# A change to a kernel

A Trainium2 kernel in raw Bass. Each change is traced through the code before it is run; then its result is given, and at the end why.

## The inputs

From the reference program:

~~~python
D_MODEL = 1024
BATCH = 1
SEQ = 256
DEPTH = 2
CTX_LEN = 256
GRID_W = 64
CONV_DIM = 512
CONV_K = 31
NA_HEADS = 8
HEAD_DIM = 64
NA_DIM = NA_HEADS * HEAD_DIM
NA_KH_MAX = 8
NA_KW = 16
ROPE_THETA = 10000.0
FFN_DIM = 2816
FFN_CONV_K = 3
N_BRANCH = 2
EPS = 1e-6
GLU_END = 2 * CONV_DIM
QKV_END = GLU_END + 3 * NA_DIM
IN_DIM = QKV_END + N_BRANCH * D_MODEL
N_META = 16
A_HEAD_DIM = 64
A_W = D_MODEL // 2
A_HEADS = A_W // A_HEAD_DIM
IDX_HEADS = 8
IDX_DIM = 64
TOPK_MAX = 256
B_HEAD_DIM = 64
B_HALF = B_HEAD_DIM // 2
B_W = D_MODEL // 4
B_HEADS = B_W // B_HEAD_DIM
C_HEAD_DIM = 64
C_W = D_MODEL // 4
C_HEADS = C_W // C_HEAD_DIM
RET_CHUNK = 128
ROPE_BASE = 10000.0
REL_BUCKETS = 32
REL_MAX_DIST = 128
D_FF = 4 * D_MODEL
Q_BLOCK = 128
IN_SIZES = (A_W, A_W, A_W, IDX_HEADS * IDX_DIM, IDX_DIM, IDX_HEADS, B_W, B_W, B_W, C_W, C_W, C_W, C_W)
IN_COLS = sum(IN_SIZES)
_first_inputs = second_inputs
_narrow_inputs = second_inputs
_drawn_inputs = setup_inputs
def setup_inputs(seed=0):
    out = dict(first_inputs(seed))
    for name, value in second_inputs(seed + 1).items():
        if name != "x":
            out[name + "_2"] = value
    return out
def setup_inputs(seed=0):
    import zlib
    import numpy as np
    out = dict(_drawn_inputs(seed))
    spreads = {}
    factors = {'na_rpb': 4.416, 'diff_lambda_2': 3.727}
    for name, (base, spread) in spreads.items():
        noise = np.random.default_rng([zlib.crc32(name.encode()), seed]).standard_normal(out[name].shape)
        drawn = base * np.exp(spread * noise) if base else spread * noise
        out[name] = jnp.asarray(drawn.astype(out[name].dtype))
    for name, factor in factors.items():
        out[name] = (out[name] * factor).astype(out[name].dtype)
    return out
~~~

## The kernel

This version passes the check below. Parts that the changes do not touch are left out, as marked.

~~~python
import math
from contextlib import ExitStack
import concourse.bass as bass
import numpy as np
from concourse import mybir
F32 = mybir.dt.float32
F32R = mybir.dt.float32r
ALU = mybir.AluOpType
ACT = mybir.ActivationFunctionType
AXX = mybir.AxisListType.X
P = 128
D = 1024
DC = D // P
SEQ = 256
CTX = 256
DEPTH = 2
# ... lines 17 to 19 left out
GRID_W = 64
CONV_C = 512 // P
TAPS = 31
HALO = TAPS // 2
HEADS = 8
HD = 64
QC = HEADS * HD // P
FF_C = 2816 // P
RPB_PAD = 128
T_BOTH = SEQ + CTX
META = 16
T2 = SEQ + META
TOPK = 64
A_HEADS = 8
IDX_HEADS = 8
B_HEADS = 4
C_HEADS = 4
FF2_C = 4 * D // P
N1, N2, N0 = META + P, T2, META
S1, S2, S0 = 0, N1, N1 + N2
S_ALL = N1 + N2 + N0
VLEN = 544
SLAB = 8 * P
RING = 4
LO_PIECES = 2
ADA_UNIT = 4
ADA_GROUP = 4
ADA_UNITS = DEPTH * 6 * D // 512
ADA_GROUPS = ADA_UNITS // ADA_GROUP
GLU_SLABS = 2 * CONV_C
QKV_V_SLABS = 4
L1_SLABS = GLU_SLABS + 2 * QC + QKV_V_SLABS + 2 * DC + DC + DC + 2 * FF_C + FF_C
L2_FRONT = 23
L2_SLABS = L2_FRONT + 8 + DC + FF2_C + FF2_C
N_SLABS = DEPTH * (L1_SLABS + L2_SLABS)
# ... lines 55 to 67 left out
TAB = {}
# ... lines 69 to 73 left out
    TAB[_name] = (_n, _n + _w)
# ... lines 75 to 78 left out
def build(nc, A, out, marks):
# ... lines 80 to 93 left out
    def done(name, key, by=1):
        s = sem(GROUP.get(name, name))
        counts[GROUP.get(name, name)] += by
        assert (name, key) not in seen, (name, key)
        seen[name, key] = counts[GROUP.get(name, name)]
        return s, by
    def again(name, n):
        counts[name] += n
    def after(name, key, plus=0):
        at_ = SAME.get(name, name)
        return sem(GROUP.get(at_, at_)), marks.get((name, key), 1) + plus
    with ctx:
        top = [16512]
        def at(name, shape, dt, offset):
            t = nc.alloc_sbuf_tensor_at(name, [P, *shape], dt, offset=offset)
            return t[(slice(None),) * (len(shape) + 1)]
# ... lines 110 to 136 left out
        work = top[0]
# ... lines 138 to 149 left out
        ada_part = at("ada_part", [2, 512], F32, work + 4096)
        p2 = at("p2", [3, S_ALL], F32, work)
        pt0 = at("pt0", [2, T2], F32, work + 5184)
        pt1 = at("pt1", [2, 384], F32, work + 7360)
        relu2 = at("relu2", [2, N1 + N2], F32, work + 5184)
        x_at = top[0]
        X = sb("X", [DC, T_BOTH])
        h_at = top[0]
# ... lines 158 to 161 left out
        g_at = top[0]
        gates = sb("gates", [2 * DC, T_BOTH])
        ada_raw = at("ada_raw", [ADA_GROUP * ADA_UNIT, SLAB], F32, g_at)
        ffa = at("ffa", [FF_C, T_BOTH], F32, g_at)
        fa_hi = at("fa_hi", [FF_C, SEQ], F32R, g_at)
        fa_lo = at("fa_lo", [FF_C, SEQ], F32R, g_at + FF_C * SEQ * 4)
        q_at = top[0]
        qT = sb("qT", [QC, T_BOTH])
        kT = sb("kT", [QC, T_BOTH])
        at_hi = at("at_hi", [QC, T_BOTH], F32R, q_at)
        at_lo = at("at_lo", [QC, T_BOTH], F32R, q_at + QC * T_BOTH * 4)
        V = sb("V", [4, 512])
        up_at = top[0]
        upad = sb("upad", [CONV_C, 2, SEQ + 2 * HALO])
        cv_at = top[0]
        cv = sb("cv", [CONV_C, T_BOTH])
# ... lines 178 to 184 stand in the diff
        o = h_at
        u_hi = at("u_hi", [DC, T2], F32R, o)
        u_lo = at("u_lo", [DC, T2], F32R, o + DC * T2 * 4)
        H = at("H", [DC, T2], F32, o + 2 * DC * T2 * 4)
        decay0 = at("decay0", [4, T2], F32, o + 3 * DC * T2 * 4)
        assert 3 * DC * T2 * 4 + 4 * T2 * 4 <= 2 * DC * T_BOTH * 4
        tab2 = at("tab2", [2 * T2 + N1 + N2 + 4 * 384], F32, x_at)
        cos2, sin2, causal = tab2[:, 0:T2], tab2[:, T2:2 * T2], tab2[:, 2 * T2:2 * T2 + N1 + N2]
        decay1 = tab2[:, 2 * T2 + N1 + N2:].rearrange("p (h n) -> p h n", h=4)
        n_tab2 = 2 * T2 + N1 + N2 + 4 * 384
        score = at("score", [N1 + N2], F32, x_at + n_tab2 * 4)
        nsel = at("nsel", [N1 + N2], F32, x_at + (n_tab2 + N1 + N2) * 4)
        assert n_tab2 + 2 * (N1 + N2) <= DC * T_BOTH
# ... lines 198 to 200 left out
        f2_hi = at("f2_hi", [FF2_C, T2], F32R, o)
        f2_lo = at("f2_lo", [FF2_C, T2], F32R, o + FF2_C * T2 * 4)
# ... lines 203 to 206 left out
        bias2 = at("bias2", [A_HEADS + B_HEADS, S_ALL], F32, o)
        o += (A_HEADS + B_HEADS) * S_ALL * 4
        wi_w = at("wi_w", [2, DC, 8], F32R, o)
        wi_r = at("wi_r", [DC, 8], F32, o + 512)
        lamp = at("lamp", [4 * 32], F32, o + 768)
        assert o + 1280 <= end1, (o, end1)
        assert g_at + 2 * FF2_C * T2 * 4 <= o
# ... lines 214 to 216 left out
        vec = at("vec", [VLEN], F32, cv_at)
        oneh = at("oneh", [2, VLEN], F32, cv_at + VLEN * 4)
        relb = at("relb", [A_HEADS + B_HEADS], F32, cv_at + 3 * VLEN * 4)
        wis, lam = small[:, 32:48], small[:, 96:104]
# ... lines 221 to 223 left out
        by_distance = nc.dram_tensor("bias_by_distance", (A_HEADS + B_HEADS, P, VLEN), F32).ap()
        by_offset = nc.dram_tensor("rpb_by_offset", (DEPTH, HEADS, 7, GRID_W, RPB_PAD), F32).ap()
        def par(layer, name, c=None, plus=0):
# ... lines 227 to 232 left out
        first = {}
# ... lines 234 to 239 left out
        def streams(ap, layer, lo=0, hi=SEQ):
# ... lines 241 to 292 left out
        def tiles2(layer):
            return TILES[0:2] if layer else TILES
        def cols2(layer, key=False):
# ... lines 296 to 303 left out
        def ada_area(u):
            return u if u < ADA_GROUP else u - ADA_GROUP if u < 7 else (u - 7) % 2
        def ada_before(u):
            return None if u < ADA_GROUP else u - ADA_GROUP if u < 7 else u - 3 if u < 9 else u - 2
# ... lines 308 to 312 left out
        def _(sp):
            def load(i, it=None):
                plus = 0 if it is None else it * 8
                if i >= RING:
                    sp.wait_ge(sem("w_lo_ready"), i - RING + 1 + plus)
                src = A["wstream"][i] if it is None else A["wstream"][bass.ds(i + plus, 1)].rearrange("a p n -> (a p) n")
                sp.dma_start(raw[:, i % RING, :], src).then_inc(sem(f"slab_landed{i % RING}"), 16)
            def load_ada(u):
                name, _ = ada_landed(u)
                before = ada_before(u)
                for q in range(ADA_UNIT):
                    if before is not None:
                        sp.wait_ge(sem("ada_slab_read"), ADA_UNIT * before + q + 1)
                    sp.dma_start(ada_raw[:, ADA_UNIT * ada_area(u) + q, :], A["wada"][ADA_UNIT * u + q]).then_inc(sem(name), 16)
            def spread_rows(layer, h):
                off = ((layer * HEADS + h) * 15 + 4) * RPB_PAD
                src = bass.AP(A["rpb"].tensor, off, [[RPB_PAD, 7], [0, GRID_W], [1, RPB_PAD]])
                sp.dma_start(by_offset[layer, h], src).then_inc(*done(f"rpb_rows{layer}", h, 16))
            for u in range(ADA_GROUP - 1):
                load_ada(u)
            load(0)
            load(1)
            load_ada(ADA_GROUP - 1)
            load(2)
            load(3)
            for u in range(ADA_GROUP, ADA_GROUP + 3):
                load_ada(u)
            for i in range(RING, 2 * RING):
                load(i)
            start = 2 * RING
            for u in range(ADA_GROUP + 3, ADA_UNITS):
                load_ada(u)
                load(start)
                if u % 2 and u // 2 - 3 < HEADS:
                    spread_rows(0, u // 2 - 3)
                start += 1
            for h in range(HEADS):
# ... lines 350 to 361 stand in the diff
            for c in range(DC - 4, DC):
                sp.wait_ge(*after(f"stored{c % 4}", c))
        def landed(i):
            return sem(f"slab_landed{i % RING}"), 16 * (i // RING + 1)
        @block.gpsimd
        def _(pool):
# ... lines 368 to 375 left out
            reps = N_SLABS // 8
            with pool.Fori(0, reps) as it:
                for b in range(8):
                    rest(b, it)
            for q in range(reps * 8, N_SLABS):
                rest(q)
        @block.scalar
        def _(act):
# ... lines 384 to 391 left out
            def ahead(i):
                while nxt[0] <= min(i + RING - 1, N_SLABS - 1):
                    round_weights(nxt[0])
                    nxt[0] += 1
            def copy(dst, src, **kw):
                return act.activation(dst, src, ACT.Copy, **kw)
            tb = A["tables"]
            act.dma_start(cst[:, :], tb[:, TAB["ident"][0]:TAB["sel"][1]]).then_inc(*done("const_in", 0, 16))
            act.dma_start(cvec[:, :, :], A["cvec"]).then_inc(*done("const_in", 1, 16))
            act.dma_start(X[:, :, :], A["x_in"]).then_inc(*done("x_in", 0, 16))
            act.dma_start(prm[:, :, :], A["prm1"]).then_inc(*done("prm_in", 0, 16))
            act.dma_start(tab1[:, :], tb[:, TAB["cos1"][0]:TAB["win"][1]]).then_inc(*done("tab1_in", 0, 16))
            act.dma_start(prm2[:, :, :], A["prm2"]).then_inc(*done("const2_in", 0, 16))
            act.dma_start(fin_g[:, :, :], A["fin_g"]).then_inc(*done("const2_in", 1, 16))
            act.wait_ge(*after("const_in", 1))
            act.activation(cth[:, :, :], cvec[:, :, :], ACT.Tanh, scale=0.5).then_inc(*done("c_tanh", 0))
            def ada_copy(g):
                act.wait_ge(sem("ada_slab_read"), ADA_GROUP * ADA_UNIT * (g + 1))
# ... lines 410 to 423 stand in the diff
                for c in range(DC):
                    if slab is not None:
                        ahead(slab + c)
# ... lines 427 to 436 left out
            def norm_round(tag, hi, shift, streams_):
                for c in range(DC):
                    act.wait_ge(*after("normed", (tag, c)))
                    for st, cols in streams_:
                        if shift is None:
                            i = copy(hi[:, c, cols], nb[:, c % 4, cols])
# ... lines 443 to 454 stand in the diff
                def shift(row):
                    return lambda c, st: mod[:, layer, row + c, st:st + 1]
                if layer == 0:
# ... lines 458 to 469 left out
                def attend(kind, n):
                    if kind == "gate":
                        ahead(s + n)
                        act.wait_ge(*after("chunk", (layer, "gate", n)))
                        act.activation(gates[:, n, 0:T], lin[n % 2][:, 0:T], ACT.Tanh, scale=0.5)\
                            .then_inc(*done("gate_out", (layer, n)))
                    elif kind == "Sx":
                        for t in range(2):
                            act.wait_ge(*after("attn_max", (layer, n, t)))
# ... lines 479 to 486 stand in the diff
                            m = 4 * (n % 2) + 2 + t
                            act.activation(p_c[:, t, :], aux[2][:, t * 256:(t + 1) * 256], ACT.Exp, bias=small[:, m:m + 1],
                                           accum_out=small[:, 8 + m:9 + m]).then_inc(*done("attn_exp", (layer, n, 2 + t)))
# ... lines 490 to 516 left out
                for c in range(CONV_C):
                    ahead(s)
                    act.wait_ge(*after("chunk", (layer, "glu_g", c)))
# ... lines 520 to 527 left out
                for c in range(2 * QC):
                    ahead(s)
                    act.wait_ge(*after("chunk", (layer, "qk", c)))
                    Tq = T if c < QC else T_BOTH
                    dst = (qT[:, c, 0:Tq] if c < QC else kT[:, c - QC, 0:Tq])
                    copy(dst, lin[c % 4][:, 0:Tq], scale=HD ** -0.5 if c < QC else 1.0)\
                        .then_inc(*done("qk_out", (layer, c)))
# ... lines 535 to 542 stand in the diff
                attend("Sx", 0)
                for tt in range(4):
                    act.wait_ge(*after("chunk", (layer, "v", tt)))
# ... lines 546 to 552 stand in the diff
                for step in L1_PLAN:
                    attend(*step)
                s += 2 * DC
                act.wait_ge(*after("ln_var", (layer, CONV_C - 1)))
# ... lines 557 to 563 left out
                        copy(cv_hi[:, c - 1, 0:T], nb[:, c - 1, 0:T]).then_inc(*done("conv_hi", (layer, c - 1)))
                for m in range(DC):
                    ahead(s)
                    act.wait_ge(*after("merged", (layer, m)))
# ... lines 568 to 577 stand in the diff
                    plus = 0 if it is None else it * 4
                    act.wait_ge(sem("up_out"), base_up + j + 1 + plus)
                    dst = fa_hi[:, j, :] if it is None else fa_hi[:, bass.ds(j + plus, 1), :].rearrange("p a t -> p (a t)")
                    copy(dst, lin[(2 * b + 1) % 4][:, 0:SEQ]).then_inc(*done("up_hi", (layer, j)))
                def up(j, b, it=None):
                    plus = 0 if it is None else it * 4
                    for w, buf in enumerate((up_a, up_g)):
# ... lines 585 to 591 left out
                        cc = w * FF_C + j
                        wcol, bcol = par(layer, "fdw", 2 * FF_C + cc, plus), par(layer, "fdwb", cc, plus)
# ... lines 594 to 597 left out
                            up_hi(j - 1, (b - 1) % 4, it)
                    act.wait_ge(sem("up_conv"), 2 * (base_up + j + 1) + plus * 2)
                    act.activation(up_t[:, b % 2, 0:T], up_g[:, b % 2, 0:T], ACT.Tanh)\
# ... lines 601 to 614 stand in the diff
                        act.wait_ge(sem("slab_used"), s_down + j - 1 + plus)
                    src = ffa[:, j, 0:T] if it is None else ffa[:, bass.ds(j + plus, 1), 0:T].rearrange("p a t -> p (a t)")
                    if j < 2:
# ... lines 618 to 620 left out
                    copy(dn_hi[:, j % 2, 0:T], src).then_inc(*done("down_hi", (layer, j)))
# ... lines 622 to 625 left out
                        round_weights(nxt[0] + b, it)
                for j in range(2):
                    up(j, j)
# ... lines 629 to 638 stand in the diff
                        up(2 + b, b, it)
                nxt[0] = up_first + 40
                again("up_mid", 4 * 2 * 4)
                again("up_tanh", 4 * 4)
                if layer:
                    again("up_hi", 4 * 4)
                    up_hi(FF_C - 1, 1)
                s += 2 * FF_C
                ahead(s)
                ahead(s + 1)
                if layer == 0:
# ... lines 650 to 652 left out
                    with act.Fori(0, 2) as it:
                        for b in range(8):
                            down(5 + b, b, it)
                    nxt[0] = dn_first + 16
# ... lines 657 to 664 stand in the diff
                            round_weights(dn_first + b, it)
                    nxt[0] = dn_first + 16
                    ahead(s + FF_C - 1)
            def network2(layer):
                s = first["l2", layer]
# ... lines 670 to 687 stand in the diff
                act.wait_ge(*after("lam_sum", (layer, 1)))
                act.activation(lam[:, 2:4], lam[:, 0:2], ACT.Exp).then_inc(*done("lam_exp", layer))
                for step in L2_PLAN:
                    kind, k = step[0:2]
                    if kind == "slab":
                        c = k
                        ahead(s + L2_AT[step])
                        act.wait_ge(*after("chunk", (layer, "p2", c)))
# ... lines 696 to 702 left out
                    elif kind == "vals":
                        ahead(s + L2_AT[step])
                        if step[2] == 3:
                            for tt in range(3):
                                n = P if tt else META
                                act.wait_ge(*after("chunk", (layer, "v2", k, tt)))
                                copy(V2[0:n, tt, k * 512:(k + 1) * 512], lin[(l2_bank(step) + tt) % 4][0:n, :])\
                                    .then_inc(*done("v2_out", (layer, k, tt)))
                    elif kind == "index":
# ... lines 712 to 714 left out
                        act.activation(relu2[:, k % 2, :], aux[k % 2][:, 0:N1 + N2], ACT.Relu)\
                            .then_inc(*done("index_relu", (layer, k)))
                    elif kind == "S" and UNITS[k][0] != "c":
                        act.wait_ge(*after("max2", (layer, k, len(tiles2(layer)) - 1)))
# ... lines 719 to 727 left out
                    elif kind == "T" and UNITS[k][0] != "c" and UNITS[k][0::2] != ("b", 0):
# ... lines 729 to 731 left out
                        copy(pt0[0:META, k % 2, cols2(layer)], aux[k % 2][0:META, cols2(layer)]).then_inc(*done("pt2", (layer, k, 0)))
# ... lines 733 to 742 left out
                    elif kind == "bc_square":
                        act.wait_ge(*after("gate2", (layer, GC + 1)))
                        act.wait_ge(*after("unit_out", (layer, C_HEADS + 2 * B_HEADS - 1)))
# ... lines 746 to 791 left out
                reps = (min(s + FF2_C + RING - 1, N_SLABS) - f2) // 8
# ... lines 793 to 803 left out
        def _(pe):
# ... lines 805 to 810 left out
            def three(o, i, k, a_hi, a_lo, start, stop, col=None):
                s = i % RING
                hi, lo = w_hi[:, s, k * P:(k + 1) * P], w_lo[:, s, k * P:(k + 1) * P]
# ... lines 814 to 816 left out
            def chunk(i, b, T, a_hi, a_lo, key, reader, h_key=None, t0=0):
# ... lines 818 to 876 left out
            def network1(layer):
# ... lines 878 to 966 left out
                def attention_branch(m):
                    weights(s + m)
                    claim(m % 4)
                    if m == 0:
                        pe.wait_ge(*after("attn_lo", (layer, HEADS - 1)))
# ... lines 972 to 997 left out
                if layer == 0:
                    pe.wait_ge(*after("vec_in", 2))
# ... lines 1000 to 1004 left out
                def up(j, b, it=None):
                    plus = 0 if it is None else it * 4
                    for w in range(2):
# ... lines 1008 to 1012 left out
                        else:
                            pe.wait_ge(sem("up_conv"), 2 * (FF_C * layer + j - 2) + w + 1 + plus * 2)
# ... lines 1015 to 1023 left out
                def down(j, ms, it=None):
                    plus = 0 if it is None else it * 8
                    weights(s + j, it)
                    pe.wait_ge(sem("down_lo"), FF_C * layer + j + 1 + plus)
# ... lines 1028 to 1046 left out
                if layer == 0:
# ... lines 1048 to 1058 left out
                    down(FF_C - 1, range(DC)).then_inc(*done("slab_used", s + FF_C - 1))
                else:
                    down_kept(0, range(4, DC))
                    down_kept(1, range(4, DC))
                    pe.wait_ge(*after("up_kept", layer))
# ... lines 1064 to 1070 left out
            def rope(layer, c):
                claim(5)
                src = qT[:, c, 0:SEQ] if c < QC else kT[:, c - QC, 0:SEQ]
                pe.wait_ge(*after("qk_out", (layer, c)))
                pe.matmul(aux[1][:, 0:SEQ], perm1, src, start=True, stop=True).then_inc(*done("rope_turn", (layer, c)))
                readers[5] = ("rope_part", (layer, c))
            def scores_x(layer, h):
                r = slice((h % 2) * HD, (h % 2) * HD + HD)
                c = h // 2
                pe.wait_ge(*after("rope_out", (layer, 2 * QC - 1)))
# ... lines 1081 to 1125 left out
            def network2(layer):
# ... lines 1127 to 1228 left out
                def ff2(j, ms):
# ... lines 1230 to 1257 left out
            def mix2(layer, s, m, ks):
# ... lines 1259 to 1264 left out
                elif m == 0:
                    pe.wait_ge(*after("unit_lo", (layer, A_HEADS - 1)))
# ... lines 1267 to 1333 left out
        def _(dve):
# ... lines 1335 to 1374 left out
            dve.memset(cs[:, :, :], 0.0).then_inc(*done("c_silu_part", 0))
# ... lines 1376 to 1379 left out
            tt(cs[:, :, 0:2], cth[:, :, :], cvec[:, :, :], ALU.mult).then_inc(*done("c_silu", 0))
# ... lines 1381 to 1406 left out
            def network1(layer):
# ... lines 1408 to 1425 left out
                for c in range(CONV_C):
# ... lines 1427 to 1429 left out
                    dve.wait_ge(*after("chunk", (layer, "glu_a", c), ))
# ... lines 1431 to 1436 left out
                def tap(count):
                    for c, t in taps[:count]:
                        n = 2 if layer == 0 else 1
                        src = upad[:, c, 0:n, t:t + SEQ]
                        w = par(layer, "dw", c * TAPS + t)
                        dst = streams(cv[:, c, :], layer)
                        if t == 0:
                            if c == 0:
                                dve.wait_ge(*after("glu_out", (layer, CONV_C - 1)))
                                if layer:
                                    dve.wait_ge(*after("vec_out", 0))
                            ts(dst, src, w, ALU.mult, par(layer, "dwb", c), ALU.add).then_inc(*done("conv_tap", (layer, c, t)))
                        else:
                            dve.wait_ge(*after("conv_tap", (layer, c, t - 1)))
                            stt(dst, src, w, dst, ALU.mult, ALU.add).then_inc(*done("conv_tap", (layer, c, t)))
                    del taps[:count]
                def biased_max(h, units):
                    bh = biash[:, h % 2, :, :]
                    if 0 in units:
                        dve.wait_ge(*after(f"bias_in{h % 2}", (layer, h, 1, 1)))
# ... lines 1457 to 1460 left out
                    for u in units:
# ... lines 1462 to 1470 left out
                        dve.tensor_reduce(small[:, m:m + 1], x, AXX, ALU.max, negate=True).then_inc(*done("attn_max", (layer, h, u)))
# ... lines 1472 to 1486 left out
                for c in range(2 * QC):
                    ada_here(GLU_SLABS + c)
                    src = qT[:, c, 0:SEQ] if c < QC else kT[:, c - QC, 0:SEQ]
                    dve.wait_ge(*after("rope_turn", (layer, c)))
                    tt(nt[:, c % 2, 0:SEQ], aux[1][:, 0:SEQ], sin1, ALU.mult).then_inc(*done("rope_part", (layer, c)))
                    tt(src, src, cos1, ALU.mult).then_inc(*done("rope_cos", (layer, c)))
                    dve.wait_ge(*after("rope_cos", (layer, c)))
                    dve.wait_ge(*after("rope_part", (layer, c)))
                    tt(src, src, nt[:, c % 2, 0:SEQ], ALU.add).then_inc(*done("rope_out", (layer, c)))
# ... lines 1496 to 1544 left out
                for m in range(DC):
                    dve.wait_ge(*after("chunk", (layer, "branch", m)))
                    if m == 0:
                        dve.wait_ge(*after("gate_out", (layer, 2 * DC - 1)))
                    if m:
                        dve.wait_ge(*after("merged", (layer, m - 1)))
# ... lines 1551 to 1555 left out
                    tt(nr[:, m % 2, 0:T], nt[:, 0, 0:T], nt[:, 1, 0:T], ALU.add).then_inc(*done("merged", (layer, m)))
# ... lines 1557 to 1560 left out
                for m in range(DC):
                    dve.wait_ge(*after("chunk", (layer, "mix", m)))
# ... lines 1563 to 1570 left out
                if layer == 0:
                    dve.wait_ge(*after("vec_made", 0))
                    for b, (lo, hi) in enumerate(((0, 512), (512, VLEN))):
                        i = tt(vec[0:12, lo:hi], aux[1 + b][0:12, 0:hi - lo], oneh[0:12, 1, lo:hi], ALU.add)
                        i.then_inc(*(done("vec_ready", 0) if b else done("vec_part", 0)))
# ... lines 1576 to 1602 left out
                def up_rest(j, b, it=None):
                    plus = 0 if it is None else it * 4
                    dve.wait_ge(sem("up_hi"), j + 1 + plus)
                    hi, lo = (x[:, j, :] if it is None else x[:, bass.ds(j + plus, 1), :].rearrange("p a t -> p (a t)")
                              for x in (fa_hi, fa_lo))
                    tt(lo, lin[(2 * b + 1) % 4][:, 0:T], hi.bitcast(F32), ALU.subtract).then_inc(*done("up_split", j))
                def down(j, b, it=None):
                    plus = 0 if it is None else it * 8
                    dve.wait_ge(sem("down_hi"), base + j + 1 + plus)
                    src = ffa[:, j, 0:T] if it is None else ffa[:, bass.ds(j + plus, 1), 0:T].rearrange("p a t -> p (a t)")
# ... lines 1613 to 1625 left out
                if layer == 0:
# ... lines 1627 to 1632 left out
                    down(FF_C - 1, 0)
                else:
                    again("up_split", 16)
                    up_rest(FF_C - 1, 1)
                    seen["up_kept", layer] = counts["up_split"]
                ps = parts(layer)
                tag = (layer + 1, 1) if layer + 1 < DEPTH else ("fin", 1)
                n_norm = T_BOTH if layer + 1 < DEPTH else SEQ
                for m in range(DC):
                    dve.wait_ge(*(after("down_sum", (layer, m)) if m < DC - 1 else after("chunk", (layer, "down"))))
# ... lines 1643 to 1649 left out
            def rope2(layer, c):
                cols = cols2(layer, is_key(c))
                src = pj[:, c, cols]
                dve.wait_ge(*after("rope2_turn", (layer, c)))
                tt(nt[:, c % 2, cols], aux[1][:, cols], sin2[:, cols], ALU.mult).then_inc(*done("rope2_part", (layer, c)))
                tt(src, src, cos2[:, cols], ALU.mult).then_inc(*done("rope2_cos", (layer, c)))
                dve.wait_ge(*after("rope2_part", (layer, c)))
                dve.wait_ge(*after("rope2_cos", (layer, c)))
                tt(src, src, nt[:, c % 2, cols], ALU.add).then_inc(*done("rope2_out", (layer, c)))
            def biased_max(layer, t):
                name, h, _ = UNITS[t]
# ... lines 1661 to 1667 stand in the diff
                tt(s, s, bias2[:, h if name == "a" else A_HEADS + h, 0:n_all], ALU.add).then_inc(*done("biased2", (layer, t)))
                dve.wait_ge(*after("biased2", (layer, t)))
                if name == "a":
                    tt(s[:, 0:N1 + N2], s[:, 0:N1 + N2], nsel[:, :], ALU.add).then_inc(*done("chosen2", (layer, t)))
                    dve.wait_ge(*after("chosen2", (layer, t)))
                for n_, (lo, n) in enumerate(tiles2(layer)):
                    m = 3 * (t % 3) + n_
                    dve.tensor_reduce(small[:, m:m + 1], aux[t % 2][:, lo:lo + n], AXX, ALU.max, negate=True)\
                        .then_inc(*done("max2", (layer, t, n_)))
            def probabilities(layer, t):
                name, h, comp = UNITS[t]
                if name == "c":
                    if layer == 0:
                        dve.wait_ge(*after("tab2_in", 1))
# ... lines 1682 to 1684 left out
                    tt(pt0[0:META, t % 2, cols2(layer)], aux[t % 2][0:META, cols2(layer)], decay0[0:META, h, cols2(layer)], ALU.mult)\
                        .then_inc(*done("pt2c", (layer, t, 0)))
                    tt(pt1[:, t % 2, :], aux[2][:, 0:384], decay1[:, h, :], ALU.mult).then_inc(*done("pt2c", (layer, t, 1)))
                    return
                m = 3 * (t % 3)
                last = len(tiles2(layer)) - 1
# ... lines 1691 to 1693 left out
                if name == "b" and comp:
                    ts(small[:, 18 + m:19 + m + last], small[:, 18 + m:19 + m + last], lam[:, 5:6], ALU.mult).then_inc(*done("recip2b", (layer, t)))
# ... lines 1696 to 1705 left out
            def network2(layer):
                if layer == 0:
                    inverse(rinv[:, 0:SEQ], "norm_root", "norm_rinv", ("fin", 1))
                    dve.wait_ge(*after("const2_in", 1))
                    for c in range(DC):
                        stt(H[:, c, META:T2], X[:, c, 0:SEQ], fin_g[:, 0, c:c + 1], rinv[:, 0:SEQ], ALU.mult, ALU.mult)\
                            .then_inc(*done("fin1", c))
                    dve.wait_ge(*after("meta_in", 0))
# ... lines 1714 to 1717 left out
                dve.wait_ge(*after("lam_in", layer))
                for j in range(2):
                    if j:
                        dve.wait_ge(*after("lam_sum", (layer, 0)))
                    dve.tensor_tensor_reduce(small[:, 64:96], lamp[:, 64 * j:64 * j + 32], lamp[:, 64 * j + 32:64 * j + 64],
                                             1.0, 0.0, ALU.mult, ALU.add, lam[:, j:j + 1])\
                        .then_inc(*done("lam_sum", (layer, j)))
                lam_i = lambda_init(layer)
                dve.wait_ge(*after("lam_exp", layer))
                tt(lam[:, 4:5], lam[:, 3:4], lam[:, 2:3], ALU.subtract).then_inc(*done("lam_part", (layer, 2)))
                dve.wait_ge(*after("lam_part", (layer, 2)))
                ts(lam[:, 5:6], lam[:, 4:5], lam_i, ALU.subtract).then_inc(*done("lam_part", (layer, 3)))
# ... lines 1730 to 1734 left out
                tt(wi_w[:, 1, :, :], wi_r[:, :, :], wi_w[:, 0, :, :].bitcast(F32), ALU.subtract).then_inc(*done("wi_lo", layer))
# ... lines 1736 to 1741 left out
                for step in VECTOR_PLAN:
                    kind, k = step[0:2]
                    if kind == "wi":
                        dve.wait_ge(*after("wi_made", layer))
                        ts(wis, aux[2][:, 0:16], IDX_HEADS ** -0.5 * 64 ** -0.5, ALU.mult).then_inc(*done("wi_out", layer))
                        if layer == 0:
                            dve.wait_ge(*after("tab2_in", 1))
                        dve.wait_ge(*after("wi_out", layer))
                    elif kind == "index":
                        h = k
                        dve.wait_ge(*after("index_relu", (layer, h)))
                        for t, (lo, n) in enumerate(((S1, N1), (S2, N2))):
                            w = wis[:, 8 * t + h:8 * t + h + 1]
                            src = relu2[:, h % 2, lo:lo + n]
# ... lines 1756 to 1762 left out
                        if h == IDX_HEADS - 1:
                            dve.wait_ge(*after("index_sum", (layer, h)))
                            tt(score[:, :], score[:, :], causal, ALU.add).then_inc(*done("top", (layer, 0)))
                            dve.wait_ge(*after("top", (layer, 0)))
                    elif kind == "top":
                        r = k
                        for t, (lo, n) in enumerate(((S1, N1), (S2, N2))):
                            dve.max(small[:, 48 + 8 * t:56 + 8 * t], score[:, lo:lo + n]).then_inc(*done("top", (layer, 1, r, t)))
                        for t, (lo, n) in enumerate(((S1, N1), (S2, N2))):
                            dve.wait_ge(*after("top", (layer, 1, r, t)))
                            dve.match_replace(score[:, lo:lo + n], small[:, 48 + 8 * t:56 + 8 * t], score[:, lo:lo + n], TAKEN)\
                                .then_inc(*done("top", (layer, 2, r, t)))
                        dve.wait_ge(*after("top", (layer, 2, r, 1)))
# ... lines 1776 to 1812 left out
                for m in range(DC):
                    dve.wait_ge(*after("chunk", (layer, "mix2", m)))
                    tt(H[:, m, cols2(layer)], lin[m % 4][:, cols2(layer)], H[:, m, cols2(layer)], ALU.add).then_inc(*done("mix2_out", (layer, m)))
# ... lines 1816 to 1827 left out
                def ff1_rest(j, b, it=None):
# ... lines 1829 to 1831 left out
                    hi, lo = (x[:, j, cols] if it is None else x[:, bass.ds(j + plus, 1), cols].rearrange("p a t -> p (a t)")
                              for x in (f2_hi, f2_lo))
                    tt(lo, lin[b % 4][:, cols], hi.bitcast(F32), ALU.subtract).then_inc(*done("ff1_out", (layer, j)))
# ... lines 1835 to 1844 left out
                for m in range(DC):
                    dve.wait_ge(*(after("ff2_sum", (layer, m)) if m < DC - 1 else after("chunk", (layer, "ff2"))))
                    tt(H[:, m, cols2(layer)], bank[m][:, cols2(layer)], H[:, m, cols2(layer)], ALU.add).then_inc(*done("ff2_out", (layer, m)))
# ... lines 1848 to 1865 left out
def shape_tables():
# ... lines 1867 to 1887 left out
    pos = np.arange(SEQ)
# ... lines 1889 to 1950 left out
        at = {"qa": 0, "ka": 512, "va": 1024, "qi": 1536, "ki": 2048, "qb": 2120, "kb": 2376, "vb": 2632,
              "qc": 2888, "kc": 3144, "vc": 3400, "gc": 3656}
# ... lines 1953 to 2015 left out
~~~

## The check

Each version is built for the chip and then run in the instruction-level simulator with its race detector on. The run must end, and the outputs must be finite and agree with the reference within bounds. A version can fail by a data race, a semaphore race, a deadlock, NaN or inf, wrong values, a read of memory that it has not written, or a refusal by the build. The simulator fills memory that was never written with NaN and refuses most reads of bytes that still belong to an earlier tile.

## Change 1, to the kernel above

~~~diff
--- before.py
+++ after.py
@@ -178,7 +178,7 @@
         cv_hi = at("cv_hi", [CONV_C, T_BOTH], F32R, up_at)
         cv_lo = at("cv_lo", [CONV_C, T_BOTH], F32R, cv_at)
         biash = sb("biash", [2, 2, 256])
-        cs = at("cs", [DC, 32], F32, top[0] - 2 * 256 * 4)
+        cs = at("cs", [DC, 32], F32, work + 8192)
         tab1 = sb("tab1", [2 * SEQ + GRID_W])
         end1 = top[0]
         cos1, sin1, win = tab1[:, 0:SEQ], tab1[:, SEQ:2 * SEQ], tab1[:, 2 * SEQ:2 * SEQ + GRID_W]
@@ -350,12 +350,85 @@
                 load(start + h)
                 spread_rows(1, h)
             start += HEADS
-            reps = (N_SLABS - start) // 8
-            with sp.Fori(0, reps) as it:
-                for b in range(8):
-                    load(start + b, it)
-            for i in range(start + reps * 8, N_SLABS):
-                load(i)
+            pos = [start]
+            def loads(upto):
+                reps = (upto - pos[0]) // 8
+                if reps > 1:
+                    with sp.Fori(0, reps) as it:
+                        for b in range(8):
+                            load(pos[0] + b, it)
+                    pos[0] += reps * 8
+                while pos[0] < upto:
+                    load(pos[0])
+                    pos[0] += 1
+            def load_bias(layer, h):
+                if h >= 2:
+                    sp.wait_ge(*after("attn_max", (layer, h - 2, 1)))
+                elif layer:
+                    sp.wait_ge(*after("attn_max", (layer - 1, HEADS - 2 + h, 1)))
+                for t in range(2):
+                    for r in range(2):
+                        off = ((layer * HEADS + h) * 7 + 3 - (2 * t + r)) * GRID_W * RPB_PAD + GRID_W - 1
+                        src = bass.AP(by_offset.tensor, off, [[RPB_PAD - 1, GRID_W], [GRID_W * RPB_PAD, 4], [1, GRID_W]])
+                        sp.dma_start(biash[r * GRID_W:(r + 1) * GRID_W, h % 2, t, :]
+                                     .rearrange("p (a b) -> p a b", a=4), src)\
+                            .then_inc(*done(f"bias_in{h % 2}", (layer, h, t, r), 16))
+            def load_bias2(layer, r):
+                lo, n, off = ((S1, N1, T2 - 1 - META), (S2, N2, T2 - 1 - META - P), (S0, N0, T2 - 1))[r]
+                sp.dma_start(bias2[:, :, lo:lo + n],
+                             bass.AP(by_distance.tensor, off, [[VLEN - 1, P], [P * VLEN, A_HEADS + B_HEADS], [1, n]]))\
+                    .then_inc(*done("bias2_in", (layer, r), 16))
+            for layer in range(DEPTH):
+                gate = first["l1", layer] + GLU_SLABS + 2 * QC + QKV_V_SLABS
+                loads(gate)
+                sp.wait_ge(*after(f"rpb_rows{layer}", HEADS - 1))
+                load_bias(layer, 0)
+                loads(gate + 1)
+                load_bias(layer, 1)
+                for h in range(2, HEADS):
+                    loads(gate + 2 * h + 2)
+                    load_bias(layer, h)
+                if layer == 0:
+                    up_slab = gate + 4 * DC
+                    loads(up_slab + 1)
+                    sp.wait_ge(*after("merged", (0, DC - 1)))
+                    tb = A["tables"]
+                    sp.dma_start(oneh[0:32, 0, :], tb[0:32, TAB["onehot"][0]:TAB["onehot"][1]]).then_inc(*done("vec_in", 0, 16))
+                    sp.dma_start(oneh[0:12, 1, :], tb[0:12, TAB["vmask"][0]:TAB["vmask"][1]]).then_inc(*done("vec_in", 1, 16))
+                    sp.dma_start(relb[0:32, :], A["rel_bias"]).then_inc(*done("vec_in", 2, 16))
+                    loads(up_slab + 24)
+                    sp.wait_ge(*after("vec_ready", 0))
+                    sp.dma_start(by_distance, vec[0:12, :].unsqueeze(1).to_broadcast((12, P, VLEN)))\
+                        .then_inc(*done("vec_out", 0, 16))
+                else:
+                    down_slab = first["l2", 0] - FF_C
+                    loads(down_slab + 7)
+                    sp.wait_ge(*after("up_kept", layer))
+                    sp.wait_ge(*after("vec_out", 0))
+                    sp.dma_start(H[:, :, 0:META], A["meta"]).then_inc(*done("meta_in", 0, 16))
+                    sp.dma_start(wi_r[:, :, :], A["wi"][0]).then_inc(*done("wi_in", 0, 16))
+                    sp.dma_start(lamp[:, :], A["lam"][0:1, :].to_broadcast((P, P))).then_inc(*done("lam_in", 0, 16))
+                    sp.dma_start(decay0[0:16, :, :], tb[0:16, TAB["decay0"][0]:TAB["decay0"][1]]
+                                 .rearrange("p (h n) -> p h n", h=4)).then_inc(*done("tab2_in", 0, 16))
+                    for r in range(3):
+                        loads(down_slab + 9 + 2 * r)
+                        load_bias2(0, r)
+            front = first["l2", 0]
+            loads(front + 7)
+            sp.wait_ge(*after("fin1", DC - 1))
+            sp.dma_start(tab2[:, :], tb[:, TAB["cos2"][0]:TAB["decay1"][1]]).then_inc(*done("tab2_in", 1, 16))
+            loads(front + L2_SLABS - FF2_C)
+            sp.wait_ge(*after("lam_sum", (0, 1)))
+            sp.dma_start(lamp[:, :], A["lam"][1:2, :].to_broadcast((P, P))).then_inc(*done("lam_in", 1, 16))
+            sp.wait_ge(*after("wi_lo", 0))
+            sp.dma_start(wi_r[:, :, :], A["wi"][1]).then_inc(*done("wi_in", 1, 16))
+            front = first["l2", 1]
+            loads(front + 8)
+            sp.wait_ge(*after("chunk", (0, "ff2")))
+            for r in range(2):
+                loads(front + 8 + r)
+                load_bias2(1, r)
+            loads(N_SLABS)
             for c in range(DC):
                 sp.wait_ge(*after("out_ready", c))
                 sp.dma_start(out[c * P:(c + 1) * P, :], nb[:, c % 4, 0:SEQ]).then_inc(*done(f"stored{c % 4}", c, 16))
@@ -410,14 +483,6 @@
                 if g >= 2:
                     act.wait_ge(*after("ada_turned", g - 2))
                 copy(ada_part[:, g % 2, :], aux[2 + g % 2][:, :]).then_inc(*done("ada_part_out", g))
-            def load_bias(layer, h):
-                for t in range(2):
-                    for r in range(2):
-                        off = ((layer * HEADS + h) * 7 + 3 - (2 * t + r)) * GRID_W * RPB_PAD + GRID_W - 1
-                        src = bass.AP(by_offset.tensor, off, [[RPB_PAD - 1, GRID_W], [GRID_W * RPB_PAD, 4], [1, GRID_W]])
-                        act.dma_start(biash[r * GRID_W:(r + 1) * GRID_W, h % 2, t, :]
-                                      .rearrange("p (a b) -> p a b", a=4), src)\
-                            .then_inc(*done(f"bias_in{h % 2}", (layer, h, t, r), 16))
             def root(dst, mean, name, key):
                 act.activation(dst, mean, ACT.Sqrt, bias=eps[:, 0:1]).then_inc(*done(name, key))
             def norm(tag, X_, T, k_ready, summed=True, slab=None):
@@ -443,12 +508,6 @@
                         else:
                             i = act.activation(hi[:, c, cols], nb[:, c % 4, cols], ACT.Identity, bias=shift(c, st))
                         i.then_inc(*(done("norm_hi", (tag, c)) if st == streams_[-1][0] else done("norm_hi_part", (tag, c, st))))
-            def load_bias2(layer):
-                nh = A_HEADS + B_HEADS
-                for r, (lo, n, off) in enumerate(((S1, N1, T2 - 1 - META), (S2, N2, T2 - 1 - META - P), (S0, N0, T2 - 1))):
-                    act.dma_start(bias2[:, :, lo:lo + n],
-                                  bass.AP(by_distance.tensor, off, [[VLEN - 1, P], [P * VLEN, nh], [1, n]]))\
-                        .then_inc(*done("bias2_in", (layer, r), 16))
             def network1(layer):
                 T = n_tok(layer)
                 first_slab = first["l1", layer]
@@ -479,8 +538,6 @@
                             m = 4 * (n % 2) + t
                             act.activation(px(n)[:, t, :], bank[sx_bank(n, t)][:, :], ACT.Exp, bias=small[:, m:m + 1],
                                            accum_out=small[:, 8 + m:9 + m]).then_inc(*done("attn_exp", (layer, n, t)))
-                        if n and n + 1 < HEADS:
-                            load_bias(layer, n + 1)
                     elif kind == "Sc" and layer == 0:
                         act.wait_ge(*after("attn_max", (layer, n, 3)))
                         for t in range(2):
@@ -535,8 +592,6 @@
                     ada_here(GLU_SLABS + c)
                     s += 1
                 act.wait_ge(*after("glu_out", (layer, CONV_C - 1)))
-                act.wait_ge(*after(f"rpb_rows{layer}", HEADS - 1))
-                load_bias(layer, 0)
                 for q in range(QKV_V_SLABS):
                     ahead(s + q)
                     ada_here(GLU_SLABS + 2 * QC + q)
@@ -546,7 +601,6 @@
                     copy(V[:, tt, :], lin[tt][:, :]).then_inc(*done("v_out", (layer, tt)))
                 s += QKV_V_SLABS
                 ada_here(GLU_SLABS + 2 * QC + QKV_V_SLABS)
-                load_bias(layer, 1)
                 attend("Sc", 0)
                 if layer == 0:
                     act.wait_ge(*after("ada_turned", ADA_GROUPS - 1))
@@ -568,10 +622,6 @@
                     copy(y_hi[:, m, 0:T], nr[:, m % 2, 0:T]).then_inc(*done("merge_hi", (layer, m)))
                     s += 1
                 s += DC
-                if layer == 0:
-                    act.dma_start(oneh[0:32, 0, :], tb[0:32, TAB["onehot"][0]:TAB["onehot"][1]]).then_inc(*done("vec_in", 0, 16))
-                    act.dma_start(oneh[0:12, 1, :], tb[0:12, TAB["vmask"][0]:TAB["vmask"][1]]).then_inc(*done("vec_in", 1, 16))
-                    act.dma_start(relb[0:32, :], A["rel_bias"]).then_inc(*done("vec_in", 2, 16))
                 norm((layer, 2), X, T, lambda c: ("mix_out", (layer, c)), False, s - DC)
                 norm_round((layer, 2), h_hi, shift(3 * DC), parts(layer))
                 def up_hi(j, b, it=None):
@@ -601,14 +651,6 @@
                         .then_inc(*done("up_tanh", (layer, j)))
                 base_up = FF_C * layer
                 s_down = s + 2 * FF_C
-                def second_network_tables():
-                    act.wait_ge(*after("vec_out", 0))
-                    act.dma_start(H[:, :, 0:META], A["meta"]).then_inc(*done("meta_in", 0, 16))
-                    act.dma_start(wi_r[:, :, :], A["wi"][0]).then_inc(*done("wi_in", 0, 16))
-                    act.dma_start(lamp[:, :], A["lam"][0:1, :].to_broadcast((P, P))).then_inc(*done("lam_in", 0, 16))
-                    act.dma_start(decay0[0:16, :, :], tb[0:16, TAB["decay0"][0]:TAB["decay0"][1]]
-                                  .rearrange("p (h n) -> p h n", h=4)).then_inc(*done("tab2_in", 0, 16))
-                    load_bias2(0)
                 def down(j, b, it=None):
                     plus = 0 if it is None else it * 8
                     if it is not None or j >= 2:
@@ -629,10 +671,6 @@
                 if layer == 0:
                     for j in range(2):
                         down(j, j)
-                if layer == 0:
-                    act.wait_ge(*after("vec_ready", 0))
-                    act.dma_start(by_distance, vec[0:12, :].unsqueeze(1).to_broadcast((12, P, VLEN)))\
-                        .then_inc(*done("vec_out", 0, 16))
                 up_first = nxt[0]
                 with act.Fori(0, 5) as it:
                     for b in range(4):
@@ -657,8 +695,6 @@
                     again("down_hi", 8)
                     down(FF_C - 1, 0)
                 else:
-                    act.wait_ge(*after("up_kept", layer))
-                    second_network_tables()
                     dn_first = nxt[0]
                     with act.Fori(0, 2) as it:
                         for b in range(8):
@@ -670,18 +706,10 @@
                 if layer == 0:
                     norm(("fin", 1), X, SEQ, lambda c: ("down_out", (1, c)), False)
                     act.wait_ge(*after("meta_in", 0))
-                else:
-                    act.dma_start(lamp[:, :], A["lam"][layer:layer + 1, :].to_broadcast((P, P)))\
-                        .then_inc(*done("lam_in", layer, 16))
-                    act.dma_start(wi_r[:, :, :], A["wi"][layer]).then_inc(*done("wi_in", layer, 16))
                 norm((layer, 3), H, T2, lambda c: ("fin1", c) if layer == 0 else ("ff2_out", (0, c)), layer == 0)
-                if layer == 0:
-                    act.dma_start(tab2[:, :], tb[:, TAB["cos2"][0]:TAB["decay1"][1]]).then_inc(*done("tab2_in", 1, 16))
                 ahead(s)
                 both = [(0, slice(0, T2))]
                 norm_round((layer, 3), u_hi, None, both)
-                if layer:
-                    load_bias2(layer)
                 ahead(s + 1)
                 act.wait_ge(*after("wi_in", layer))
                 copy(wi_w[:, 0, :, :], wi_r[:, :, :]).then_inc(*done("wi_hi", layer))
@@ -1661,7 +1689,7 @@
                 if name == "c":
                     return
                 if t == C_HEADS:
-                    dve.wait_ge(*after("bias2_in", (layer, 2)))
+                    dve.wait_ge(*after("bias2_in", (layer, len(tiles2(layer)) - 1)))
                 dve.wait_ge(*after("score2", (layer, t)))
                 n_all = sum(n for _, n in tiles2(layer))
                 s = aux[t % 2][:, 0:n_all]
~~~

### Trace

1. Hunks in order.
 - H1: `cs` ([8, 32] F32, 1024 bytes) moves from the upper half of `biash` to `work + 8192`.
 - H2: the sync queue's plain loop of slab loads becomes `loads(upto)`, mixed with `load_bias`, `load_bias2`, and the `vec_in`, `vec_out`, `meta_in`, `wi_in`, `lam_in` and `tab2_in` transfers. The SBUF buffers they write are `biash`, `bias2`, `oneh`, `relb`, `H`, `wi_r`, `lamp`, `decay0`, `tab2`.
 - H3 to H5: `load_bias` and `load_bias2` leave the scalar engine, with the call after `Sx`.
 - H6, H7: the calls for heads 0 and 1 leave, with the scalar wait on `rpb_rows`.
 - H8 to H12: the scalar copies of the other transfers leave, with the waits on `vec_out`, `vec_ready` and `up_kept`.
 - H13: the vector wait on `bias2_in` becomes index `len(tiles2(layer)) - 1`.

2. `cs` bytes. `ada_part` is [2, 512] F32 at `work + 4096`, so it ends at `work + 8192`. `cs` takes 8192 to 9216, next to it with no overlap. `relu2` (5184 to 8512) and `pt1` (7360 to 10432) overlap it but belong to the second network, long after the last ada unit. Which first-network scratch lies at `work + 8192` is set in lines 138 to 149, which are left out. The reason for the move is visible: head 1's bias goes to `biash[:, 1]`, the old place of `cs`, and no longer follows the last ada use on the scalar engine.

3. Position of the sync queue on entry to the new code. `ADA_UNITS` = 2*6*1024/512 = 24. Slabs 0 to 7 are loaded first and `start = 2 * RING` = 8. The loop `for u in range(ADA_GROUP + 3, ADA_UNITS)` runs u = 7 to 23, 17 trips, loading slabs 8 to 24, so `start` = 25. Then `for h in range(HEADS)` runs `load(start + h)` for slabs 25 to 32, and `start += HEADS` gives 33. So `pos = [33]`.

4. First trip, layer 0. `gate = first["l1", 0] + GLU_SLABS + 2 * QC + QKV_V_SLABS`. The stream begins with this network, so it is 0 + 8 + 8 + 4 = 20. (The `first` table is left out, but `down_slab = first["l2", 0] - FF_C` in the layer 1 branch fits the order l1/0, l1/1, l2/0, l2/1.) `loads(20)` with `pos[0]` = 33: reps = -13 // 8 = -2, not above 1, and the while loop makes no trip. That is harmless by itself. The wait on `rpb_rows0` closes, because u = 7, 9, ..., 21 spread heads 0 to 7. Then comes `load_bias(0, 0)`.

5. Question: can the sync queue reach `load_bias(0, 0)` before anyone needs its result? Each `load(i)` with `i >= RING` first runs `sp.wait_ge(sem("w_lo_ready"), i - RING + 1 + plus)`. Load 26 needs 23, load 27 needs 24, load 32 needs 29. Thus head 0's bias is issued only once slabs 0 to 28 have been rounded. The sync engine runs its own stream in program order and a wait stops it, so the transfer cannot pass the earlier loads.

6. Which slabs does the scalar engine round before it needs that bias? `ahead(i)` rounds through i + RING - 1 = i + 3. The scalar code does glu (slabs 0 to 7), qk (8 to 15), then `for q in range(QKV_V_SLABS): ahead(s + q)` with s = 16. The last call is `ahead(19)`, rounding through slab 22. Next in program order stands `attend("Sx", 0)`, ahead of the V copies and `L1_PLAN`. Its first line is `act.wait_ge(*after("attn_max", (layer, n, t)))`.

7. Who signals `attn_max` (0, 0, 0)? The vector engine in `biased_max(0, units)`, by the `tensor_reduce` with `done("attn_max", (layer, h, u))`. Before that it executes `if 0 in units: dve.wait_ge(*after(f"bias_in{h % 2}", (layer, h, 1, 1)))`. `bias_in0` for (0, 0, 1, 1) is now incremented solely by `load_bias(0, 0)` on the sync queue.

8. Can `w_lo_ready` pass 23 without the scalar engine? The low piece is what remains after the high rounding, which `round_weights` on the scalar engine issues. The body of `rest` is left out, but `load(i)` and `landed(i)` fix the count at one per slab, and slab 23's high piece is issued only by the next `ahead`, at gate 0 (slab 20) or later. That stands behind `Sx` 0. So the semaphore stops at 23.

9. The cycle with numbers: the scalar engine waits for `attn_max` (0, 0, 0); the vector engine waits for `bias_in0`; the sync queue stands in `load(27)` waiting for `w_lo_ready` >= 24; that needs slab 23 rounded by the scalar engine. Slabs through 26 can have landed, so no data shortage frees it. Is there slack, such as the ada units still turning? `ada_here` copies ada parts, and the visible code advances `nxt` only through `ahead` in this phase. In the old code the scalar engine issued `load_bias(layer, 0)` before the V slabs, independent of the sync queue, so no such cycle existed.

10. A correction to a tempting reading of step 4: the bounds `gate`, `gate + 1`, `gate + 2 * h + 2` look like enough lead for each head. For layer 0 the position is already past them until `gate + 2 * h + 2` > 33, that is h = 6 (34). The bounds do nothing for heads 0 to 5; the fault is the prologue having loaded 13 slabs beyond `gate`.

11. Layer 1 for comparison. There `loads(gate)` stops at the first gate slab minus one. Before `Sx` 0, the `ahead` for V slab 3 wants the slab at gate + 2 to be rounded, hence landed. With only `gate - 1` loaded, `round_weights(gate)` on the scalar engine waits for its slab. `load_bias(1, 0)` needs `attn_max` (0, 6, 1), already past; head 1's bias, after `loads(gate + 1)`, needs (0, 7, 1), also past; for h = 2, `loads(gate + 6)` covers gate + 2. Load gate + 5 needs slab gate + 1 rounded, available by `ahead(gate - 1)`, and head 0's bias stands ahead of that load, so nothing locks.

12. Bias slots. `load_bias(h)` for h >= 2 waits `attn_max` (h - 2, 1), after unit 1 of the last reader of slot h % 2. That orders the overwrite.

13. Second network. Layer 1 loads `bias2` for r = 0, 1 only; `tiles2(1)` is `TILES[0:2]`, so the changed wait names index 1, which exists, and layer 0 keeps index 2. But only `bias_in` style counting is relied on: `bias2_in` is shared by three transfers, so layer 0's final wait is for the full count. Its layer 1 wait likewise counts all issued. The overwrite follows `chunk` (0, "ff2"), late enough.

14. Weighing. The cycle of steps 5 to 9 sits early in layer 0, and depends on program order and counts rather than timing, so every schedule meets it. The unseen scratch at `work + 8192` is only a possibility. The forecast is a deadlock at the first attention head, with the sync queue held at slab 27.

Verdict before the run: it deadlocks (chance of passing: 4 in 100).

### Result

The version deadlocked.

~~~text
DeadlockException: Deadlock detected!
simulate(): machine quiescent with 32 timeline(s) still parked — deadlock:
  core 0 I-1282: parked on SemWait { wait: SyncWait { sync_type: semaphore, id: 134, ant_name: Some("w_hi_ready"), wait_mode: sem_ge_reg, wait_value: None, wait_reg: Some("Pool_tmp_1279") }, receive_overhead_ns: 35 }
  core 0 I-1452: parked on SemWait { wait: SyncWait { sync_type: semaphore, id: 114, ant_name: Some("attn_max"), wait_mode: sem_ge_imm, wait_value: Some(1), wait_reg: None }, receive_overhead_ns: 8 }
  core 0 I-15464: parked on SemWait { wait: SyncWait { sync_type: semaphore, id: 112, ant_name: Some("bias_in0"), wait_mode: sem_ge_imm, wait_value: Some(64), wait_reg: None }, receive_overhead_ns: 7 }
[cut]
~~~

## Trying a fix

Steps 5 to 9 found it: `attn_max` 1 is the scalar engine's wait, `bias_in0` 64 the vector engine's, `w_hi_ready` the pool's. The sync wait is cut. Heads 0 and 1 must follow slab 22, heads 2 to 5 the prologue's later slabs.

~~~diff
--- before.py
+++ after.py
@@ -329,4 +329,16 @@
                 src = bass.AP(A["rpb"].tensor, off, [[RPB_PAD, 7], [0, GRID_W], [1, RPB_PAD]])
                 sp.dma_start(by_offset[layer, h], src).then_inc(*done(f"rpb_rows{layer}", h, 16))
+            def load_bias(layer, h):
+                if h >= 2:
+                    sp.wait_ge(*after("attn_max", (layer, h - 2, 1)))
+                elif layer:
+                    sp.wait_ge(*after("attn_max", (layer - 1, HEADS - 2 + h, 1)))
+                for t in range(2):
+                    for r in range(2):
+                        off = ((layer * HEADS + h) * 7 + 3 - (2 * t + r)) * GRID_W * RPB_PAD + GRID_W - 1
+                        src = bass.AP(by_offset.tensor, off, [[RPB_PAD - 1, GRID_W], [GRID_W * RPB_PAD, 4], [1, GRID_W]])
+                        sp.dma_start(biash[r * GRID_W:(r + 1) * GRID_W, h % 2, t, :]
+                                     .rearrange("p (a b) -> p a b", a=4), src)\
+                            .then_inc(*done(f"bias_in{h % 2}", (layer, h, t, r), 16))
             for u in range(ADA_GROUP - 1):
                 load_ada(u)
@@ -346,8 +358,14 @@
                 if u % 2 and u // 2 - 3 < HEADS:
                     spread_rows(0, u // 2 - 3)
+                    if u // 2 - 3 == HEADS - 1:
+                        sp.wait_ge(*after("rpb_rows0", HEADS - 1))
+                        load_bias(0, 0)
+                        load_bias(0, 1)
                 start += 1
             for h in range(HEADS):
                 load(start + h)
                 spread_rows(1, h)
+                if h % 2 == 0:
+                    load_bias(0, 2 + h // 2)
             start += HEADS
             pos = [start]
@@ -362,16 +380,4 @@
                     load(pos[0])
                     pos[0] += 1
-            def load_bias(layer, h):
-                if h >= 2:
-                    sp.wait_ge(*after("attn_max", (layer, h - 2, 1)))
-                elif layer:
-                    sp.wait_ge(*after("attn_max", (layer - 1, HEADS - 2 + h, 1)))
-                for t in range(2):
-                    for r in range(2):
-                        off = ((layer * HEADS + h) * 7 + 3 - (2 * t + r)) * GRID_W * RPB_PAD + GRID_W - 1
-                        src = bass.AP(by_offset.tensor, off, [[RPB_PAD - 1, GRID_W], [GRID_W * RPB_PAD, 4], [1, GRID_W]])
-                        sp.dma_start(biash[r * GRID_W:(r + 1) * GRID_W, h % 2, t, :]
-                                     .rearrange("p (a b) -> p a b", a=4), src)\
-                            .then_inc(*done(f"bias_in{h % 2}", (layer, h, t, r), 16))
             def load_bias2(layer, r):
                 lo, n, off = ((S1, N1, T2 - 1 - META), (S2, N2, T2 - 1 - META - P), (S0, N0, T2 - 1))[r]
@@ -381,10 +387,11 @@
             for layer in range(DEPTH):
                 gate = first["l1", layer] + GLU_SLABS + 2 * QC + QKV_V_SLABS
-                loads(gate)
-                sp.wait_ge(*after(f"rpb_rows{layer}", HEADS - 1))
-                load_bias(layer, 0)
-                loads(gate + 1)
-                load_bias(layer, 1)
-                for h in range(2, HEADS):
+                if layer:
+                    loads(gate)
+                    sp.wait_ge(*after(f"rpb_rows{layer}", HEADS - 1))
+                    load_bias(layer, 0)
+                    loads(gate + 1)
+                    load_bias(layer, 1)
+                for h in range(2 if layer else 6, HEADS):
                     loads(gate + 2 * h + 2)
                     load_bias(layer, h)
~~~

At u = 21 slab 22 is issued and the last row spread, so heads 0 and 1 follow without needing any slab that the scalar engine rounds after `Sx` 0. Heads 2 to 5 follow slabs 25, 27, 29 and 31, exactly the change's own bounds. Each head is loaded once, in the old order, so the counts hold. The risks are the left-out `L1_PLAN`, scratch at `work + 8192` and the later transfers, which the deadlock hid. Chance of passing: 72 in 100.

The patched version passed the check.

The run confirms the new order in the simulator; on a chip it was not run. The patch cures the cycle and keeps the transfers on the sync queue, but `load_ada(22)`, `load(23)` and all that follows them on that queue now stand behind the wait for `rpb_rows0`. "Heads 0 and 1 must follow slab 22" is false: behind the patch's wait on `rpb_rows0` for `HEADS - 1` they must follow the last layer 0 row, which the prologue places after `load(22)`, and head 0 must be issued before `load(27)`. How late head 1 may be issued depends on the left-out `L1_PLAN`. No run tested a hunk alone.

## Why change 1 failed

The deciding rule comes from the code: a queue's waits hold back everything behind them, and here four queues' waits close a cycle: the scalar engine waits for the vector engine, that for the sync queue, that for the pool's low pieces, and the pool for the scalar engine's high pieces. Before the change the scalar engine issued the first two biases itself, so they did not stand behind `load(27)`; the row transfers that it waited for before them came from the sync queue, the last issued just after `load(22)`. A chip would hang too (not run); the Trainium skill's page "Debugging Trainium Hangs" names unsatisfiable semaphore waits as a cause.

The trace in hindsight. The forecast was right, and by the real cause. Steps 5 to 9 decided it; step 10 gave the reason why the bounds did not help, with 33 against 20. One clause is false: step 9 calls the old `load_bias(layer, 0)` independent of the sync queue, but it stood behind the scalar wait on `rpb_rows0`, whose last increment the sync queue issues at u = 21, after `load(22)`. That load needs a count of 19, which `ahead(15)` already gives by rounding through slab 18, so the step's conclusion that the old code had no such cycle stands. Step 8 rested on the left-out body of `rest`, and step 4 on the left-out `first` table; the message fits both. The sync queue's exact stopping slab is not in the printed message. The patched version keeps `cs` at `work + 8192`, which settles that doubt for the check.

To carry over. When transfers move from a consumer's queue to the queue that feeds a ring, count how many ring slots the earlier prologue already waits for, and compare this with what the consumer releases before it needs the transfer; a bound such as `loads(gate)` does nothing once the position has passed it.
